# A change to a kernel

A Trainium2 kernel in raw Bass. Each change is traced through the code before it is run; then its result is given, and at the end why.

## The inputs

From the reference program:

~~~python
D_MODEL = 1024
BATCH = 1
SEQ = 512
DEPTH = 2
N_HEADS = 16
N_KV_HEADS = 2
HEAD_DIM = 64
GROUP = N_HEADS // N_KV_HEADS
ROT_DIM = HEAD_DIM // 4
ROPE_THETA = 500000.0
WINDOW = 128
BLOCK = 128
CONV_CH = D_MODEL // 2
CONV_WIDTH = 31
D_FF = -(-(8 * D_MODEL) // (3 * 256)) * 256
EPS = 1e-6
Q_W = N_HEADS * HEAD_DIM
KV_W = N_KV_HEADS * HEAD_DIM
IN_W = Q_W + 2 * KV_W + 2 * CONV_CH + 2 * D_MODEL
SPLITS = tuple(int(s) for s in np.cumsum([Q_W, KV_W, KV_W, CONV_CH, CONV_CH, D_MODEL])[:])
DEPTH_2 = 1
CHUNK = 128
RET_HEADS = 4
RET_DK = 128
RET_DV = 256
RET_QK_W = RET_HEADS * RET_DK
RET_V_W = RET_HEADS * RET_DV
SGU_GROUPS = 4
SGU_W = 1024
SGU_GW = SGU_W // SGU_GROUPS
D_FF_2 = 2816
CONV_W = 3
ROPE_BASE = 10000.0
IN_SPLITS = (RET_QK_W, RET_QK_W, RET_V_W, RET_V_W, SGU_W, SGU_W, D_MODEL, D_MODEL)
IN_W_2 = sum(IN_SPLITS)
_drawn_inputs = setup_inputs
def setup_inputs(seed=0):
    out = dict(first_inputs(seed))
    for name, value in second_inputs(seed + 1).items():
        if name != "x":
            out[name + "_2"] = value
    return out
def setup_inputs(seed=0):
    import zlib
    import numpy as np
    out = dict(_drawn_inputs(seed))
    spreads = {}
    factors = {'norm_mix': 3.009,
     'q_norm': 8.0,
     'k_norm': 8.0,
     'sinks': 18.089,
     'conv_ln_g': 3.41,
     'conv_ln_b': 3.681,
     'sgu_ln_b_2': 20.338,
     'b_spatial_2': 19.359,
     'conv_b_2': 4.06,
     'sgu_ln_g_2': 5.611,
     'g_post_mix_2': 3.79,
     'g_pre_ffn_2': 3.029,
     'g_post_ffn_2': 4.334}
    for name, (base, spread) in spreads.items():
        noise = np.random.default_rng([zlib.crc32(name.encode()), seed]).standard_normal(out[name].shape)
        drawn = base * np.exp(spread * noise) if base else spread * noise
        out[name] = __import__('jax').numpy.asarray(drawn.astype(out[name].dtype))
    for name, factor in factors.items():
        out[name] = (out[name] * factor).astype(out[name].dtype)
    return out
~~~

## The kernel

This version passes the check below. Parts that the changes do not touch are left out, as marked.

~~~python
from contextlib import ExitStack, contextmanager
import concourse.bass as bass
from concourse import mybir
import numpy as np
ALU = mybir.AluOpType
ACT = mybir.ActivationFunctionType
F32 = mybir.dt.float32
F32R = mybir.dt.float32r
P = 128
D = 1024
T = 512
KT = D // P
TB = T // P
DEPTH = 2
HEADS, KV_HEADS, HD = 16, 2, 64
QT = HEADS * HD // P
CONV_CH, TAPS = 512, 31
CT = CONV_CH // P
# ... lines 19 to 22 left out
ROT = HD // 4
RH, DK, DV = 4, 128, 256
SGU_G = 4
DWIN = T + (TB - 1) * P
CH = 2048
HALF = FT // 2 * P
TAPS_U, TAPS_KV = ((4, 6), (3,), (2, 3, 1), (2, 4)), (1, 1)
TAPS_Q = ((2, 0, 2, 4), (2, 2, 2, 4)) + 2 * ((2, 2, 3, 3),) + (QT - 4) * ((2, 2, 2, 3),)
# ... lines 31 to 35 left out
L_UG, L_KV, L_QG, L_GB, L_CO, L_OUT, L_GU, L_DOWN = 4, 2, 8, 4, 2, 4, 22, 16
L_CHUNKS = L_UG + L_KV + L_QG + L_GB + L_CO + L_OUT + L_GU + L_DOWN
S_SV, S_U, S_SGU, S_RET, S_AR, S_RO, S_OUT, S_UP, S_DOWN = 4, 4, 8, 12, 4, 4, 4, 22, 11
# ... lines 39 to 45 stand in the diff
B_GP, B_GF, B_GO, B_DL, B_G0, B_CV = 0, 8, 16, 24, 32, 40
B_N = B_CV + 8 * FT
class Loops:
# ... lines 49 to 52 left out
    def count(self, sem):
        if sem.name not in self.counts:
            self.counts[sem.name] = Count(self.eng, sem)
        return self.counts[sem.name]
    @contextmanager
    def loop(self, start, end):
# ... lines 59 to 70 left out
        for k, c in self.counts.items():
            base, n = outer.get(k, (0, 0))
            c.base, c.n = base, n + (end - start) * strides[k]
class Count:
    def __init__(self, eng, sem):
        self.eng, self.sem, self.base, self.n = eng, sem, 0, 0
    def up(self, by=1):
        self.n += by
        return by
    def skip(self, by=1):
        self.n += by
    def next(self, by=1):
        self.n += by
        return self.base + self.n
    def now(self, back=0):
        return self.base + (self.n - back)
def program(nc, W, X, CONST, PARL, PARS, ROPE1, ROPE2, SGT, DIST, GOUT, OUT, strides):
    with ExitStack() as ctx:
# ... lines 89 to 94 left out
        cst = sb("cst", [P, C_N])
        parl = sb("parl", [P, A_N])
        pars = sb("pars", [P, B_N])
        rstd = sb("rstd", [P, T])
        ssum = sb("ssum", [P, T])
        sq = sb("sq", [P, 2, T])
        tA = sb("tA", [P, T + 2])
        tB = sb("tB", [P, T + 2])
        tC = sb("tC", [P, T])
        tD = sb("tD", [P, T])
# ... lines 105 to 111 left out
        sm = sb("small", [P, 6, 8])
# ... lines 113 to 115 left out
        def phase(*tensors):
            made = []
            with ExitStack() as inner:
                for name, shape, dt in tensors:
                    made.append(inner.enter_context(nc.sbuf_tensor(name, shape, dt)))
            return made
# ... lines 122 to 125 left out
        (ga, y, apad, qh, ql, kh, kl, vh, vl, pr, pth, ptl, rope1, em) = phase(
            ("gate_a", [P, KT, T], F32), ("conv_y", [P, CT, T], F32), ("conv_in", [P, CT, PADW], F32),
            ("q_hi", [P, 2, T], F32R), ("q_lo", [P, 2, T], F32R), ("k_hi", [P, 2, T], F32R),
            ("k_lo", [P, 2, T], F32R), ("v_hi", [P, TB, 2, 192], F32R), ("v_lo", [P, TB, 2, 192], F32R),
            ("probs", [P, 2, 4, 256], F32), ("pt_hi", [P, 2, 896], F32R), ("pt_lo", [P, 2, 896], F32R),
            ("rope1", [P, 2, T], F32), ("eye_mask", [P, 512], F32R))
# ... lines 132 to 138 left out
        (us, svh, svl, sv, gtab, btab, st, _, bsp, wspr, wsph, wspl) = phase(
            ("u_gelu", [P, KT, T], F32), ("sv_hi", [P, TB, D], F32R), ("sv_lo", [P, TB, D], F32R),
            ("sv", [P, TB, D], F32), ("sgu_g", [P, D], F32), ("sgu_b", [P, D], F32),
            ("bn", [P, TB, S_SV, 6], F32), ("sgu_pad", [P, 2 * D - TB * S_SV * 6], F32),
            ("sgu_bias", [P, SGU_G, P], F32), ("w_sp", [P, SGU_G, P], F32),
            ("w_sp_hi", [P, SGU_G, P], F32R), ("w_sp_lo", [P, SGU_G, P], F32R))
# ... lines 145 to 156 stand in the diff
            ("og_lo", [P, KT, T], F32R), ("sig_ar", [P, KT, T], F32))
        z, wo = phase(("z", [P, KT, T], F32), ("w_out", [P, S_OUT, 2, CH], F32R))
        def psum(name, shape):
# ... lines 160 to 164 left out
        mi = psum("misc", [P, T])
        def sem(name):
            return ctx.enter_context(nc.semaphore(name))
# ... lines 168 to 177 left out
        s_w = sem("w_ready")
        s_mm = sem("tile_ready")
        s_half = sem("half_done")
        s_mmf = sem("tile_taken")
        s_ms = sem("misc_ready")
        s_msf = sem("misc_taken")
# ... lines 184 to 187 left out
        s_rot = sem("vector_to_pe")
# ... lines 189 to 191 left out
        s_sqv = sem("square_for_vector")
# ... lines 193 to 197 left out
        s_m = sem("max_ready")
        s_e = sem("exp_ready")
# ... lines 200 to 205 stand in the diff
        s_qn = sem("q_scale_ready")
        s_rl = sem("denominator_ready")
# ... lines 208 to 216 left out
        s_do = sem("vector_own")
        s_gel = sem("gelu_ready")
        s_og = sem("retention_ready")
        s_fin = sem("x_final")
        s_idle = sem("idle")
        s_out = sem("stored")
        s_free = sem("squares_used")
        s_gout = sem("output_scale_loaded")
# ... lines 225 to 230 stand in the diff
                (mm[0][:], mm[1][:])]
        halves = (slice(0, TH), slice(TH, T))
# ... lines 233 to 240 stand in the diff
        LEAD = TAPS - 1
        def tile(t, m, lo=0, hi=T):
# ... lines 243 to 248 left out
            return ap.bitcast(F32)
        block = ctx.enter_context(nc.Block())
# ... lines 251 to 257 stand in the diff
                            W[bass.ds(n, 1), :, 0:cols].rearrange("a p c -> (a p) c")).then_inc(s_raw[slot], 16)
            def stage(n0, pairs, cols=(CH, CH)):
                with L.loop(0, pairs) as i:
                    for c in range(2):
                        load(n0 + i * 2 + c, c, cols[c])
            e.dma_start(x[:, 0:1, :], X[:, 0:1, :]).then_inc(s_x0, 16)
            e.dma_start(pars[:], PARS[:]).then_inc(s_x0, 16)
            load(0, 0, CH // 2)
# ... lines 266 to 269 left out
            load(1, 1)
            e.dma_start(cst[:], CONST[:]).then_inc(s_cst, 16)
            with L.loop(0, DEPTH) as l:
                n = e.snap(l * L_CHUNKS)
                w_free.skip(1)
                e.wait_ge(s_in, l * (2 * KT) + KT)
                e.dma_start(parl[:], PARL[bass.ds(l, 1)].rearrange("a p c -> (a p) c")).then_inc(s_par, 16)
                e.dma_start(rope1[:], ROPE1[:]).then_inc(s_par, 16)
                load(n + 2, 0, CH // 2)
# ... lines 279 to 285 stand in the diff
            n = DEPTH * L_CHUNKS
            w_free.skip(1)
            e.wait_ge(s_mmf, DEPTH * L_MM + 2)
            sg = SGT[:, 2 * D:].rearrange("p (a g q) -> p a g q", a=2, g=SGU_G)
            for t, src in ((gtab, SGT[:, 0:D]), (btab, SGT[:, D:2 * D]), (bsp, sg[:, 0]), (wspr, sg[:, 1])):
                e.dma_start(t[:], src).then_inc(s_tab, 16)
            stage(n + 2, (S_SV + S_U + S_SGU) // 2 - 1)
            n += S_SV + S_U + S_SGU
            load(n, 0)
            load(n + 1, 1)
# ... lines 296 to 302 stand in the diff
            e.dma_start(gout, GOUT[:]).then_inc(s_gout, 16)
            load(n + 1, 1)
            stage(n + 2, S_DOWN // 2 - 1)
            load(n + S_DOWN - 1, 0)
            for j in range(2 * TB):
                b, cs = j // 2, slice(j % 2 * T, j % 2 * T + T)
                e.wait_ge(s_fin, j + 1)
# ... lines 310 to 312 left out
        def _(e):
# ... lines 314 to 316 left out
            guess, scale = L.count(s_qx), L.count(s_qn)
            e.sem_inc(s_sum, 2)
            added.skip(2)
            def add_squares():
                e.wait_ge(s_zs, zeroed.next())
                for k in range(KT):
# ... lines 323 to 325 left out
                    e.tensor_tensor(ssum[:], ssum[:], sq[:, k % 2, :], ALU.add).then_inc(s_sum, added.up())
            def q_scale():
# ... lines 328 to 336 left out
                e.tensor_tensor(r, r, t, ALU.mult).then_inc(s_qn, scale.up())
# ... lines 338 to 363 left out
        def _(e):
            L = Loops(e, "act", strides)
            whi_out, tiles, half, taken = L.count(s_whi), L.count(s_mm), L.count(s_half), L.count(s_mmf)
            raws = [L.count(s_raw[0]), L.count(s_raw[1])]
            misc_taken, fn, val, own = L.count(s_msf), L.count(s_fn), L.count(s_val), L.count(s_ao)
# ... lines 369 to 371 left out
            ogs, raw_q, means, guess, dens = (L.count(s) for s in (s_og, s_qr, s_hm, s_qx, s_rl))
            probs, em_out, sqv = L.count(s_p), L.count(s_em), L.count(s_sqv)
# ... lines 374 to 389 left out
            def inverse_root(src, dst, signal=None):
                e.activation(src, src, ACT.Ln).then_inc(s_ao, own.up())
                e.wait_ge(s_ao, own.now())
                told = signal or fn
# ... lines 394 to 430 left out
            def raw_query():
                e.wait_ge(s_mm, tiles.next())
                e.activation(sq[:, 0, :], mm[0][:], ACT.Square).then_inc(s_sqq, sqq.up())
                e.activation(ssum[:], mm[0][:], ACT.Copy, scale=parl[:, A_QN:A_QN + 1]).then_inc(s_qr, raw_q.up())
            def scale_guess():
# ... lines 436 to 438 left out
                e.activation(qs[:, 1, :], qs[:, 1, :], ACT.Exp, scale=-0.5).then_inc(s_qx, guess.up())
# ... lines 440 to 459 left out
            with L.loop(0, DEPTH) as l:
                e.preload_act_table_set(LN_EXP)
                e.wait_ge(s_msf, misc_taken.next())
                e.activation(rstd[:], ems, ACT.Ln).then_inc(s_ao, own.up())
                e.wait_ge(s_ao, own.now())
                e.activation(rstd[:], rstd[:], ACT.Exp, scale=-0.5).then_inc(s_fn, fn.up())
# ... lines 466 to 470 left out
                e.activation(sq[:, 1, :], pr[:, 0, 0:2, :].rearrange("p a b -> p (a b)"),
# ... lines 472 to 477 left out
                head_root()
                e.activation(eye, ident, ACT.Copy)
# ... lines 480 to 486 stand in the diff
                hi(vh[:, :, :, 64:128], spf[1][:, 0:T].rearrange("p (b k d) -> p b k d", b=TB, k=2))
                up_gate(1)
                e.preload_act_table_set(LN_EXP)
                for c in range(QT):
# ... lines 491 to 496 left out
                        normalise(1)
                        pt_hi(0)
# ... lines 499 to 505 stand in the diff
                    prep(c % 2)
                    taken.skip(2)
# ... lines 508 to 512 left out
                exps(QT - 1, 0)
                exps(QT - 1, 1)
# ... lines 515 to 531 left out
                for t, dst in enumerate((tA[:, 0:T], tC[:], tD[:], sq[:, 0, :])):
                    e.wait_ge(s_val, val.next())
                    e.activation(dst, y[:, t, :], ACT.Square).then_inc(s_sqq, sqq.up())
                tiles.skip(2)
                prep(0)
                e.wait_ge(s_msf, misc_taken.next())
                inverse_root(tB[:, 0:T], rstd_c)
                for t in range(CT):
                    e.wait_ge(s_val, val.next())
                    e.activation(y[:, t, :], y[:, t, :], ACT.Silu, scale=parl[:, A_LG + t:A_LG + t + 1],
                                 bias=parl[:, A_LB + t:A_LB + t + 1]).then_inc(s_ao, own.up())
# ... lines 543 to 627 left out
            for ct in range(KT):
# ... lines 629 to 636 left out
                e.activation(msgu[:, ct, :], msgu[:, ct, :], ACT.Sigmoid).then_inc(s_fn, fn.up())
            e.preload_act_table_set(LN_EXP)
            e.wait_ge(s_val, val.next())
            e.activation(sm[:, 1, :], sm[:, 0, :], ACT.Exp, scale=-1.0).then_inc(s_fn, fn.up())
# ... lines 641 to 645 left out
            def decay_table(hd):
                e.wait_ge(s_val, val.next())
                e.activation(dtab[:, hd, :], dtab[:, hd, :], ACT.Exp).then_inc(s_fn, fn.up())
# ... lines 649 to 653 left out
            def head_squares():
                misc_taken.skip(1)
                for d in range(2):
                    e.wait_ge(s_val, val.next())
                    e.activation(sq[:, d, :], (tC, tD)[d][:], ACT.Square).then_inc(s_fn, fn.up())
            def output_root():
                e.preload_act_table_set(LN_EXP)
                e.wait_ge(s_msf, misc_taken.next())
                inverse_root(sq[:, 0, :], sq[:, 1, :])
            for hd in range(RH):
                h = hd % 2
                tiles.skip(1)
                taken.skip(1)
                if hd:
                    head_squares()
                tiles.skip(1)
                taken.skip(1)
# ... lines 671 to 682 stand in the diff
                v_hi(3)
                for mb in range(TB):
                    e.wait_ge(s_val, val.next())
                    hi(rph[:, mb, :], (tC, tD)[mb % 2][:])
# ... lines 687 to 690 left out
                for m in (2 * hd, 2 * hd + 1):
                    e.activation(og[:, m, :], og[:, m, :], ACT.Silu).then_inc(s_fn, fn.up())
# ... lines 693 to 727 left out
            def square_half(src, m, hs):
                e.activation(sq[:, m % 2, hs], src[:, m, hs], ACT.Square).then_inc(s_sqv, sqv.up())
# ... lines 730 to 756 left out
            e.wait_ge(s_msf, misc_taken.next())
            inverse_root(tD[:], rstd[:])
            def gated_conv(m, c, cols=CH):
# ... lines 760 to 762 left out
                e.activation(tC[:], tC[:], ACT.Gelu_apprx_tanh).then_inc(s_fn, fn.up())
# ... lines 764 to 778 left out
            for b, pair in enumerate(rows):
                for d, bank in enumerate(pair):
                    e.wait_ge(s_mm, tiles.next())
                    e.activation((tC, tD)[d][:], bank, ACT.Square, scale=float(D) ** -0.5,
                                 accum_out=mx[:, 2 * b + d:2 * b + d + 1]).then_inc(s_sqv, sqv.up())
# ... lines 784 to 786 left out
        def _(e):
            L = Loops(e, "dve", strides)
            whi_in, w_out, tiles, taken = L.count(s_whi), L.count(s_w), L.count(s_mm), L.count(s_mmf)
            misc, misc_taken, fn, val = L.count(s_ms), L.count(s_msf), L.count(s_fn), L.count(s_val)
            in_out, sub, rot, own = L.count(s_in), L.count(s_sub), L.count(s_rot), L.count(s_do)
            zs, zero, qo, kvo, scores = (L.count(s) for s in (s_zs, s_zero, s_q, s_kv, s_s))
            mxs, ex, probs, pthi, ptlo = (L.count(s) for s in (s_m, s_e, s_p, s_pth, s_ptl))
# ... lines 794 to 800 stand in the diff
            e.sem_inc(s_do, 1)
            w_out.skip(2)
            taken.skip(2)
            own.skip(1)
            misc_taken.skip(1)
            tiles.skip(1)
            TT, TS, STT = e.tensor_tensor, e.tensor_scalar, e.scalar_tensor_tensor
            def step(ins):
                ins.then_inc(s_do, own.up())
                e.wait_ge(s_do, own.now())
            def prep(slot, cols=CH, first=0):
                e.wait_ge(s_whi, whi_in.next())
                TT(wlo[:, slot, first:cols], raw[:, slot, first:cols], r32(whi[:, slot, first:cols]),
                   ALU.subtract).then_inc(s_w, w_out.up())
            def prep_out(c):
                e.wait_ge(s_whi, whi_in.next())
                TT(wo[:, c, 1, :], raw[:, c % 2, :], r32(wo[:, c, 0, :]), ALU.subtract).then_inc(s_w, w_out.up())
            def take(dst, bank, op_in=None):
                e.wait_ge(s_mm, tiles.next())
                TT(dst, mm[bank][:], rstd[:] if op_in is None else op_in, ALU.mult).then_inc(s_mmf, taken.up())
            def mean_square(n, dst):
                e.wait_ge(s_ms, misc.next())
                TS(dst, mi[:], 1.0 / n, EPS, ALU.mult, ALU.add).then_inc(s_msf, misc_taken.up())
            def input_norm(dst, zero=True):
                mean_square(D, dst)
                if zero:
                    e.memset(ssum[:], 0.0).then_inc(s_zs, zs.up())
                e.wait_ge(s_fn, fn.next())
            def lo(dst, src, hi_, out=None):
                e.wait_ge(s_fn, fn.next())
                told = out or sub
                TT(dst, src, r32(hi_), ALU.subtract).then_inc(told.sem, told.up())
            def in_lo(m, g):
                e.wait_ge(s_fn, fn.next())
                STT(tile(xl, m), tile(x, m), g, r32(tile(xh, m)), ALU.mult, ALU.subtract).then_inc(s_in, in_out.up())
# ... lines 836 to 872 left out
            with L.loop(0, DEPTH) as l:
                input_norm(ems, zero=False)
                at, tapped = [0], [0] * CT
                e.wait_ge(s_zero, zero.next(5))
                e.wait_ge(s_par, par.next(32))
                kraw = pr[:, 0, 0:2, :].rearrange("p a b -> p (a b)")
# ... lines 879 to 885 left out
                def softmax_max(s, h):
                    e.wait_ge(s_s, scores.next())
                    if h == 0:
                        e.wait_ge(s_qn, scale.next())
# ... lines 890 to 907 left out
                def newton():
                    e.wait_ge(s_r2, r2.next())
                    e.wait_ge(s_msf, misc_taken.now())
# ... lines 911 to 913 left out
                e.wait_ge(s_do, own.now())
# ... lines 915 to 917 left out
                TS(rt[:], ob[:, 0:TB], HD * EPS / D, HD * EPS * EPS, ALU.mult, ALU.add).then_inc(s_of, o_taken.up())
# ... lines 919 to 923 left out
                take(tB[:, 0:T], 1)
# ... lines 925 to 928 left out
                e.tensor_copy(kraw, mm[0][:]).then_inc(s_mmf, taken.up())
                convolve(TAPS_KV[0])
                prep(0)
                convolve(TAPS_KV[1])
                take(vval, 1)
# ... lines 934 to 952 stand in the diff
                convolve(TAPS_U[2][2])
                take(tA[:, 0:T], 0)
# ... lines 955 to 961 left out
                take(tB[:, 0:T], 1)
                up_gate(3)
                sqq.skip(1 + QT)
                for c in range(QT):
# ... lines 966 to 980 left out
                    e.wait_ge(s_qr, raw_q.next())
                    TT(tB[:, 0:T], ssum[:], rope1[:, 0, :], ALU.mult).then_inc(s_mmf, taken.up())
                    convolve(TAPS_Q[c][2])
                    e.wait_ge(s_hs, sums.next())
                    TT(qs[:, 0, :].rearrange("p (h b) -> p h b", h=2),
# ... lines 986 to 995 stand in the diff
                    if c:
                        pt_lo(0)
# ... lines 998 to 1002 left out
                softmax_max(QT - 1, 0)
                softmax_max(QT - 1, 1)
# ... lines 1005 to 1015 left out
                e.wait_ge(s_do, own.now())
                TT(tC[:], y[:, 0, :], y[:, 1, :], ALU.add).then_inc(s_do, own.up())
# ... lines 1018 to 1023 left out
                e.wait_ge(s_do, own.now())
                TT(tC[:], tC[:], y[:, 2, :], ALU.add).then_inc(s_do, own.up())
                convolve(TAPS_B[5])
                e.wait_ge(s_do, own.now())
                TT(tC[:], tC[:], y[:, 3, :], ALU.add).then_inc(s_rot, rot.up())
                prep(1)
                e.memset(ssum[:], 0.0).then_inc(s_zs, zs.up())
                take(gb[4], 0)
                e.wait_ge(s_ms, misc.next())
                TS(tB[:, 0:T], mi[:], 1.0 / CONV_CH, None, ALU.mult).then_inc(s_msf, misc_taken.up())
                e.wait_ge(s_msf, misc_taken.now())
                for t in range(CT):
                    TT(y[:, t, :], y[:, t, :], tB[:, 0:T], ALU.subtract).then_inc(s_val, val.up())
# ... lines 1037 to 1144 left out
            for ct in range(KT):
# ... lines 1146 to 1151 left out
                TT(tD[:], tA[:, 0:T], us[:, ct, :], ALU.mult).then_inc(s_val, val.up())
# ... lines 1153 to 1175 left out
            STT(lg[:], pz, -2.0, tmp, ALU.mult, ALU.add).then_inc(s_do, own.up())
# ... lines 1177 to 1189 left out
            def v_take(b):
                tiles.skip(1)
                e.wait_ge(s_fn, fn.next())
                STT(rvl[:, b, :], mm[b % 2][:, 0:DV], rt[:, b:b + 1], r32(rvh[:, b, :]),
                    ALU.mult, ALU.subtract).then_inc(s_mmf, taken.up())
# ... lines 1195 to 1204 stand in the diff
                e.wait_ge(s_ms, misc.next())
                TS(sq[:, 1, :], mi[:], 1.0 / DV, None, ALU.mult).then_inc(s_msf, misc_taken.up())
                e.wait_ge(s_msf, misc_taken.now())
                TT(tC[:], tC[:], sq[:, 1, :], ALU.subtract).then_inc(s_val, val.up())
                TT(tD[:], tD[:], sq[:, 1, :], ALU.subtract).then_inc(s_val, val.up())
                e.wait_ge(s_fn, fn.next(2))
                TT(sq[:, 0, :], sq[:, 0, :], sq[:, 1, :], ALU.add).then_inc(s_rot, rot.up())
            def gate_output(hd):
                e.wait_ge(s_fn, fn.next())
                for t in (tC, tD):
                    TT(t[:], t[:], sq[:, 1, :], ALU.mult).then_inc(s_do, own.up())
                for d, t in ((0, tC), (1, tD)):
                    e.wait_ge(s_do, own.now(1 - d))
                    m = 2 * hd + d
                    TT(og[:, m, :], t[:], og[:, m, :], ALU.mult).then_inc(s_og, ogs.up())
            for hd in range(RH):
                h = hd % 2
                k_scale = float(DK) ** -0.5
                take(tA[:, 0:T], 0)
                turn_a(rqs, tA, 1.0)
                if hd:
                    centre()
                take(tB[:, 0:T], 1)
                turn_a(rks, tB, k_scale)
                if hd:
                    mean_square(DV, sq[:, 0, :])
# ... lines 1231 to 1239 stand in the diff
                for mb in range(TB + 1):
                    if mb < TB:
# ... lines 1242 to 1245 left out
                        TT((tC, tD)[mb % 2][:], spf[mb // 2][:, T * (mb % 2):T * (mb % 2) + T],
                           dtab[:, hd, win:win + T], ALU.mult).then_inc(s_val, val.up())
                    if mb:
                        lo(rpl[:, mb - 1, :], (tC, tD)[(mb - 1) % 2][:], rph[:, mb - 1, :])
                take(og[:, 2 * hd, :], 0)
                prep(1 - h)
                take(og[:, 2 * hd + 1, :], 1)
                prep(h)
                e.wait_ge(s_fn, fn.next(2))
                for t in TABLES_DURING.get(hd, ()):
                    decay_table(t)
                e.wait_ge(s_o, o_in.next())
                e.tensor_copy(tC[:], ob[:]).then_inc(s_do, own.up())
# ... lines 1259 to 1264 stand in the diff
            mean_square(DV, sq[:, 0, :])
            prep(0)
            gate_output(RH - 1)
            for m in range(2):
                lo(ogl[:, m, :], og[:, m, :], ogh[:, m, :])
            e.wait_ge(s_fn, fn.next(2))
            def ret_gate(m, c, d):
                lo(tile(ogl, m), tile(og, m), tile(ogh, m))
# ... lines 1273 to 1282 left out
            for m in range(KT):
                take(tA[:, 0:T], m % 2, ar[:, m, :])
                e.wait_ge(s_mmf, taken.now())
                TT(tD[:], tA[:, 0:T], msgu[:, m, :], ALU.add).then_inc(s_val, val.up())
# ... lines 1287 to 1294 left out
            def add_square(m, hs):
                e.wait_ge(s_sqv, sqv.next())
                e.wait_ge(s_do, own.now())
                return TT(ssum[:, hs], ssum[:, hs], sq[:, m % 2, hs], ALU.add)
            def add_one(m, hs):
                add_square(m, hs).then_inc(s_do, own.up())
            def half_norm(hs):
                e.wait_ge(s_ms, misc.next())
                TS(tD[:, hs], mi[:, hs], 1.0 / D, EPS, ALU.mult, ALU.add).then_inc(s_msf, misc_taken.up())
                e.memset(ssum[:, hs], 0.0).then_inc(s_do, own.up())
# ... lines 1305 to 1351 left out
            def gated_conv(m, b0, c, cols=CH, banks=(mm[0][:], mm[1][:])):
                for hf, src, dst in ((0, tA, tC), (4, tB, tD)):
                    e.wait_ge(s_mm, tiles.next())
                    TT(src[:, 1:T + 1], banks[hf // 4], rstd[:], ALU.mult).then_inc(s_mmf, taken.up())
# ... lines 1356 to 1359 left out
                    if hf:
                        last.then_inc(s_do, own.up())
                    else:
                        last.then_inc(s_val, val.up())
                e.wait_ge(s_do, own.now())
                e.wait_ge(s_fn, fn.next())
                TT(tD[:], tC[:], tD[:], ALU.mult).then_inc(s_val, val.up())
# ... lines 1367 to 1379 left out
            for b, pair in enumerate(rows):
                for d, bank in enumerate(pair):
                    cs = slice(d * T, d * T + T)
                    e.wait_ge(s_sqv, sqv.next())
# ... lines 1384 to 1386 left out
                    TT(zr[:, b, cs], bank, gout[:, cs], ALU.mult).then_inc(s_do, own.up())
                e.wait_ge(s_fn, fn.next())
                e.wait_ge(s_do, own.now())
                for d in range(2):
                    cs = slice(d * T, d * T + T)
                    STT(zr[:, b, cs], zr[:, b, cs], rt[:, b:b + 1], xr[:, b, cs],
                        ALU.mult, ALU.add).then_inc(s_fin, fin.up())
        @block.tensor
        def _(e):
            L = Loops(e, "pe", strides)
            w_in, tiles, half, taken = L.count(s_w), L.count(s_mm), L.count(s_half), L.count(s_mmf)
# ... lines 1398 to 1404 stand in the diff
            added.skip(2)
            MM = e.matmul
# ... lines 1407 to 1410 left out
            def product(bank, slot, at, hi_, lo_, ks, ready=None, first=True, last=True):
                for j, k in enumerate(ks):
# ... lines 1413 to 1418 left out
            def out_tile(bank, slot, at, hi_, lo_, n_k, ready=None):
                e.wait_ge(s_mmf, taken.next())
                product(bank, slot, at, hi_, lo_, range(n_k), ready).then_inc(s_mm, tiles.up())
            def small(lhs, rhs, src=None):
                if src is not None:
                    e.wait_ge(src.sem, src.next())
                e.wait_ge(s_msf, misc_taken.next())
                MM(mi[:], lhs, rhs, start=True, stop=True).then_inc(s_ms, misc.up())
# ... lines 1427 to 1430 left out
            def first_pair():
                e.wait_ge(s_w, w_in.next())
                out_tile(0, 0, 0, xh, xl, KT, inp)
                e.wait_ge(s_w, w_in.next())
# ... lines 1435 to 1441 left out
                e.wait_ge(s_w, w_in.next())
                for d in range(2):
                    out_tile(d, 1, KT * d, xh, xl, KT)
            def pair(hi_, lo_, ready=None, norm=False):
                for c in range(2):
                    e.wait_ge(s_w, w_in.next())
# ... lines 1448 to 1486 left out
            def head_sums():
# ... lines 1488 to 1490 left out
                ins.then_inc(s_hs, sums.up())
# ... lines 1492 to 1510 left out
            with L.loop(0, DEPTH) as l:
                first_pair()
                e.wait_ge(s_w, w_in.next())
                out_tile(0, 0, 0, xh, xl, KT)
                e.wait_ge(s_w, w_in.next())
                out_tile(1, 1, 0, xh, xl, KT)
                small(bd, sq[:, 1, :], sqq)
# ... lines 1518 to 1524 stand in the diff
                for kv in range(2):
                    sel = cst[:, C_SEL + kv * P:C_SEL + (kv + 1) * P]
                    ins = MM(spf[0][:, kv * T:(kv + 1) * T], sel,
                             pr[:, 0, 2:4, :].rearrange("p a b -> p (a b)"), start=True, stop=True)
                ins.then_inc(s_s, scores.up())
                for b in range(TB):
                    ins = e.transpose(spf[1][:, b * P:(b + 1) * P],
                                      pr[:, 1, b // 2, (b % 2) * P:(b % 2) * P + P], ident)
                ins.then_inc(s_s, scores.up())
                out_tile(1, 1, KT, xh, xl, KT)
                for c in range(QT):
                    e.wait_ge(s_w, w_in.next())
                    out_tile(0, c % 2, 0, xh, xl, KT)
                    e.wait_ge(s_mmf, taken.next())
                    product(1, c % 2, KT, xh, xl, range(KT // 2), last=False)
# ... lines 1540 to 1546 stand in the diff
                    if c:
                        weigh(c - 1, 0)
                    attend(c)
                    if c:
                        weigh(c - 1, 1)
                e.wait_ge(s_w, w_in.next())
# ... lines 1553 to 1558 left out
                e.wait_ge(s_w, w_in.next())
# ... lines 1560 to 1563 left out
                e.wait_ge(s_w, w_in.next())
# ... lines 1565 to 1567 left out
                e.wait_ge(s_w, w_in.next())
# ... lines 1569 to 1574 left out
                for m in range(KT):
                    if m % 4 == 0:
                        e.wait_ge(s_w, w_in.next())
# ... lines 1578 to 1595 left out
            e.wait_ge(s_w, w_in.next(2))
# ... lines 1597 to 1605 left out
            e.wait_ge(s_w, w_in.next())
            for b in range(TB):
                token_major(1, b % 2, b)
            with L.loop(1, S_SV // 2):
                for c in range(2):
                    e.wait_ge(s_w, w_in.next())
# ... lines 1612 to 1616 left out
            for ct in range(KT):
# ... lines 1618 to 1622 left out
                if ct % 2 == 0:
                    e.wait_ge(s_w, w_in.next())
# ... lines 1625 to 1628 left out
            def retain(hd):
                h = hd % 2
                e.wait_ge(s_w, w_in.next())
                out_tile(0, h, 0, xh, xl, KT)
                if hd:
                    small(ones, sq[:, 0, :], rot)
                out_tile(1, h, KT, xh, xl, KT)
                if hd:
# ... lines 1637 to 1645 stand in the diff
                for mb in range(TB):
                    cs = slice(mb * P, (mb + 1) * P)
                    mm3(spf[mb // 2][:, T * (mb % 2):T * (mb % 2) + T], rkh[:, cs], rkl[:, cs],
                                      rqh[:], rql[:], True, True).then_inc(s_s, scores.up())
                e.wait_ge(s_w, w_in.next())
# ... lines 1651 to 1653 left out
                for d, dst in ((0, ob[:]), (1, spf[0][:, 0:T])):
# ... lines 1655 to 1661 left out
            e.wait_ge(s_w, w_in.next())
# ... lines 1663 to 1666 left out
            e.wait_ge(s_w, w_in.next())
# ... lines 1668 to 1681 left out
            def small_half(hs):
                e.wait_ge(s_rot, rot.next())
                e.wait_ge(s_msf, misc_taken.next())
                MM(mi[:, hs], ones, ssum[:, hs], start=True, stop=True).then_inc(s_ms, misc.up())
            first, second = halves
            for hs in halves:
                for m in range(KT):
                    if hs is first and m % 2 == 0:
                        e.wait_ge(s_w, w_in.next())
# ... lines 1691 to 1719 left out
            for b, (left, right) in enumerate(rows):
                if b == 2:
                    e.wait_ge(s_msf, misc_taken.next())
# ... lines 1723 to 1742 left out
            for c in range(last - 1):
                e.wait_ge(s_w, w_in.next())
# ... lines 1745 to 1747 left out
                ins.then_inc(s_half, half.up())
            e.wait_ge(s_w, w_in.next())
# ... lines 1750 to 1752 left out
            e.wait_ge(s_w, w_in.next())
# ... lines 1754 to 1760 left out
def constants():
    c = np.zeros((P, C_N), np.float32)
    c[:, C_ID:C_ID + P] = np.eye(P)
# ... lines 1764 to 1780 stand in the diff
    return c
def rope_tables(theta, rot, width):
    half = rot // 2
    inv = (np.float32(theta) ** (-np.arange(0, rot, 2, dtype=np.float32) / np.float32(rot))).astype(np.float32)
    ang = (np.arange(T, dtype=np.float32)[:, None] * inv[None, :]).astype(np.float32)
    t = np.zeros((P, 2, T), np.float32)
# ... lines 1787 to 1795 stand in the diff
    return np.stack([np.maximum(d, 0), np.maximum(-d, 0)], 1).astype(np.float32)
def kernel(**inputs):
    import concourse.bacc as bacc
    from concourse.bass_utils import run_bass_kernel_spmd as run
    a = {k: np.asarray(v) for k, v in inputs.items()}
    W = np.zeros((N_CHUNKS, P, CH), np.float32)
    at = [0]
# ... lines 1803 to 1822 left out
    parl = np.zeros((DEPTH, P, A_N), np.float32)
# ... lines 1824 to 1828 left out
    for l in range(DEPTH):
# ... lines 1830 to 1845 left out
        p[:, A_KN] = np.tile(a["k_norm"][l], 2)
# ... lines 1847 to 1900 left out
~~~

## The check

Each version is built for the chip and then run in the instruction-level simulator with its race detector on. The run must end, and the outputs must be finite and agree with the reference within bounds. A version can fail by a data race, a semaphore race, a deadlock, NaN or inf, wrong values, a read of memory that it has not written, or a refusal by the build. The simulator fills memory that was never written with NaN and refuses most reads of bytes that still belong to an earlier tile.

## Change 1, to the kernel above

~~~diff
--- before.py
+++ after.py
@@ -39,7 +39,7 @@
 L_MM = 102
 S_CHUNKS = S_SV + S_U + S_SGU + S_RET + S_AR + S_RO + S_OUT + S_UP + S_DOWN
 N_CHUNKS = DEPTH * L_CHUNKS + S_CHUNKS
-C_ID, C_ONE, C_BD, C_ROT1, C_SEL, C_ROT2, C_MASK = 0, 128, 256, 384, 512, 768, 896
+C_ID, C_ONE, C_BD, C_SEL, C_MASK = 0, 128, 256, 384, 640
 C_N = 1152
 A_QN, A_KN, A_SINK, A_CW, A_CB, A_LG, A_LB, A_GF, A_GN = 0, 1, 2, 18, 142, 146, 150, 154, 162
 A_N = 170
@@ -145,12 +145,12 @@
         _, _, _, yh, yl = phase(
             ("u_gelu_", [P, KT, T], F32), ("sv_hi_", [P, TB, D], F32), ("sv_lo_", [P, TB, D], F32),
             ("y_hi", [P, KT, T], F32R), ("y_lo", [P, KT, T], F32R))
-        (msgu, og, dtab, rope2, rqh, rql, rkh, rkl, rvh, rvl, rph, rpl, rqs, rks) = phase(
+        (msgu, og, dtab, rope2, rqh, rql, rkh, rkl, rvh, rvl, rph, rpl, rqs, rks, rqx) = phase(
             ("msgu", [P, KT, T], F32), ("og", [P, KT, T], F32), ("decay", [P, RH, DWIN], F32),
             ("rope2", [P, 2, T], F32), ("rq_hi", [P, T], F32R), ("rq_lo", [P, T], F32R),
             ("rk_hi", [P, T], F32R), ("rk_lo", [P, T], F32R), ("rv_hi", [P, TB, DV], F32R),
             ("rv_lo", [P, TB, DV], F32R), ("rp_hi", [P, TB, T], F32R), ("rp_lo", [P, TB, T], F32R),
-            ("q_turned", [P, T], F32), ("k_turned", [P, T], F32))
+            ("q_turned", [P, T], F32), ("k_turned", [P, T], F32), ("q_swapped", [P, T], F32))
         _, _, dist = phase(("msgu_d", [P, KT, T], F32), ("og_d", [P, KT // 2, T], F32), ("dist", [P, 2, DWIN], F32))
         _, _, ogh, ogl, ar = phase(
             ("msgu_", [P, KT, T], F32), ("og_", [P, KT, T], F32), ("og_hi", [P, KT, T], F32R),
@@ -200,6 +200,8 @@
         s_p = sem("probs_ready")
         s_em = sem("eye_and_mask_ready")
         s_qr = sem("raw_q_ready")
+        s_kr = sem("scaled_k_ready")
+        s_sw = sem("halves_swapped")
         s_hs = sem("head_sums")
         s_hm = sem("head_means")
         s_qx = sem("q_scale_guess")
@@ -225,6 +227,7 @@
         s_xt = sem("x_row_bank_ready")
         s_xe = sem("x_row_bank_taken")
         rstd_c = sq[:, 1, :]
+        swapped1 = sq[:, 1, :]
         TH = T // 2
         gout = sq[:, :, :].rearrange("p a t -> p (a t)")
         rows = [(spf[0][:, 0:T], spf[0][:, T:2 * T]), (spf[1][:, 0:T], spf[1][:, T:2 * T]), (ob[:], mi[:]),
@@ -233,8 +236,6 @@
         ident = cst[:, C_ID:C_ID + P]
         ones = cst[:, C_ONE:C_ONE + P]
         bd = cst[:, C_BD:C_BD + P]
-        rot1 = cst[:, C_ROT1:C_ROT1 + P]
-        rot2 = cst[:, C_ROT2:C_ROT2 + P]
         two = cst[:, C_BD:C_BD + P:HD]
         ems, kt, kr, ks = (ga[:, k, :] for k in range(4, KT))
         eye, mask = em[:, 0:P], em[:, P:4 * P]
@@ -251,7 +252,11 @@
         @block.sync
         def _(e):
             L = Loops(e, "sp", strides)
-            w_free = L.count(s_w)
+            w_free, raw_q, k_in = L.count(s_w), L.count(s_qr), L.count(s_kr)
+            def swap_halves(dst, src, width, half):
+                for base in range(0, P, width):
+                    for to, at in ((base, base + half), (base + half, base)):
+                        e.dma_start(dst[to:to + half, :], src[at:at + half, :]).then_inc(s_sw, 16)
             def load(n, slot, cols=CH):
                 e.wait_ge(s_w, w_free.next())
                 e.dma_start(raw[:, slot, 0:cols],
@@ -279,7 +284,17 @@
                 load(n + 3, 1, CH // 2)
                 load(n + 4, 0)
                 load(n + 5, 1)
-                stage(n + (L_UG + L_KV), (L_QG + L_GB + L_CO + L_OUT + L_GU) // 2)
+                load(n + 6, 0)
+                load(n + 7, 1)
+                e.wait_ge(s_kr, k_in.next())
+                swap_halves(swapped1, pr[:, 0, 0:2, :].rearrange("p a b -> p (a b)"), HD, ROT // 2)
+                load(n + 8, 0)
+                for c in range(QT):
+                    e.wait_ge(s_qr, raw_q.next())
+                    swap_halves(swapped1, ssum[:], HD, ROT // 2)
+                    load(n + (9 + c), (c + 1) % 2)
+                load(n + (9 + QT), 1)
+                stage(n + (10 + QT), (L_UG + L_KV + L_QG + L_GB + L_CO + L_OUT + L_GU - 10 - QT) // 2)
                 stage(n + (L_CHUNKS - L_DOWN), L_DOWN // 2, (HALF, HALF))
                 load(n + L_CHUNKS, 0)
                 load(n + (L_CHUNKS + 1), 1)
@@ -296,7 +311,15 @@
             e.wait_ge(s_mmf, DEPTH * L_MM + 16 + 8 + 8 + 16 + 2)
             e.dma_start(rope2[:], ROPE2[:]).then_inc(s_tab2, 16)
             e.dma_start(dist[:], DIST[:]).then_inc(s_tab2, 16)
-            stage(n + 2, (S_RET + S_AR + S_RO + S_OUT + S_UP) // 2 - 1)
+            load(n + 2, 0)
+            load(n + 3, 1)
+            for hd in range(RH):
+                for i, (to, src) in enumerate(((rqx, tA), (ssum, tB))):
+                    e.wait_ge(s_mmf, DEPTH * L_MM + 16 + 8 + 8 + 16 + 2 + 8 * hd + i + 1)
+                    swap_halves(to[:], src[:, 0:T], DK, DK // 2)
+                for c in range(4 + 3 * hd, 7 + 3 * hd):
+                    load(n + c, c % 2)
+            stage(n + (4 + 3 * RH), (S_RET + S_AR + S_RO + S_OUT + S_UP - 4 - 3 * RH) // 2)
             n += S_RET + S_AR + S_RO + S_OUT + S_UP
             load(n, 0)
             e.wait_ge(s_free, 1)
@@ -480,7 +503,6 @@
                 e.activation(mask[:, 0:P], cst[:, C_MASK + P:C_MASK + 256], ACT.Copy)
                 e.activation(mask[:, P:384], cst[:, C_MASK:C_MASK + 256], ACT.Copy).then_inc(s_em, em_out.up())
                 up_gate(0)
-                misc_taken.skip(1)
                 e.wait_ge(s_s, scores.next())
                 hi(kh[:, :, :].rearrange("p a t -> p (a t)"), spf[0])
                 e.wait_ge(s_s, scores.next())
@@ -499,7 +521,6 @@
                     scale_guess()
                     if c:
                         pt_hi(1)
-                    misc_taken.skip(1)
                     e.wait_ge(s_val, val.next())
                     hi(qh[:, c % 2, :], tD[:])
                     tiles.skip(1)
@@ -671,12 +692,10 @@
                 if hd:
                     output_root()
                 v_hi(0)
-                misc_taken.skip(1)
                 e.wait_ge(s_val, val.next())
                 hi(rqh[:], rqs[:])
                 v_hi(1)
                 prep(h)
-                misc_taken.skip(1)
                 e.wait_ge(s_val, val.next())
                 hi(rkh[:], rks[:])
                 v_hi(2)
@@ -794,7 +813,7 @@
             r2, ogs, sqq = L.count(s_r2), L.count(s_og), L.count(s_sqq)
             raw_q, sums, means, scale, dens = (L.count(s) for s in (s_qr, s_hs, s_hm, s_qn, s_rl))
             o_in, o_taken, gate, gel, par = (L.count(s) for s in (s_o, s_of, s_ga, s_gel, s_par))
-            fin, sqv = L.count(s_fin), L.count(s_sqv)
+            fin, sqv, swaps, k_out = (L.count(s) for s in (s_fin, s_sqv, s_sw, s_kr))
             e.sem_inc(s_w, 2)
             e.sem_inc(s_mmf, 2)
             e.sem_inc(s_msf, 1)
@@ -934,19 +953,20 @@
                 e.wait_ge(s_ms, misc.next())
                 step(STT(kt, ems, HD * EPS, mi[:], ALU.mult, ALU.add))
                 TS(kt, kt, 1.0 / HD, None, ALU.mult).then_inc(s_msf, misc_taken.up())
+                e.memset(swapped1, 0.0).then_inc(s_do, own.up())
                 prep(1)
                 convolve(TAPS_U[2][0])
                 newton()
-                STT(kraw, kraw, parl[:, A_KN:A_KN + 1], kr, ALU.mult, ALU.mult).then_inc(s_rot, rot.up())
+                e.wait_ge(s_do, own.now())
+                STT(kraw, kraw, parl[:, A_KN:A_KN + 1], kr, ALU.mult, ALU.mult).then_inc(s_kr, k_out.up())
                 take(tA[:, 0:T], 0)
-                e.wait_ge(s_rot, rot.now())
+                e.wait_ge(s_kr, k_out.now())
                 TT(krot, kraw, rope1[:, 0, :], ALU.mult).then_inc(s_do, own.up())
                 convolve(TAPS_U[2][1])
                 take(tB[:, 0:T], 1)
-                e.wait_ge(s_ms, misc.next())
-                TT(tD[:], mi[:], rope1[:, 1, :], ALU.mult).then_inc(s_msf, misc_taken.up())
+                e.wait_ge(s_sw, swaps.next(64))
+                TT(tD[:], swapped1, rope1[:, 1, :], ALU.mult).then_inc(s_do, own.up())
                 e.wait_ge(s_do, own.now())
-                e.wait_ge(s_msf, misc_taken.now())
                 TT(krot, krot, tD[:], ALU.add).then_inc(s_rot, rot.up())
                 prep(0)
                 up_gate(2)
@@ -986,10 +1006,10 @@
                        ob[:, 0:8].rearrange("p (b h) -> p h b", h=2),
                        rt[:, :].rearrange("p (a b) -> p a b", a=1).broadcast_to([P, 2, TB]),
                        ALU.add).then_inc(s_hm, means.up())
-                    e.wait_ge(s_ms, misc.next())
-                    TT(tC[:], mi[:], rope1[:, 1, :], ALU.mult).then_inc(s_msf, misc_taken.up())
+                    e.wait_ge(s_sw, swaps.next(64))
+                    TT(tC[:], swapped1, rope1[:, 1, :], ALU.mult).then_inc(s_do, own.up())
                     e.wait_ge(s_mmf, taken.now())
-                    e.wait_ge(s_msf, misc_taken.now())
+                    e.wait_ge(s_do, own.now())
                     if c:
                         e.wait_ge(s_q, qo.now())
                     TT(tD[:], tB[:, 0:T], tC[:], ALU.add).then_inc(s_val, val.up())
@@ -1195,10 +1215,10 @@
             def turn_a(dst, src, scale):
                 e.wait_ge(s_mmf, taken.now())
                 STT(dst[:], src[:, 0:T], scale, rope2[:, 0, :], ALU.mult, ALU.mult).then_inc(s_do, own.up())
-            def turn_b(dst, src, scale, dst_hi, dst_lo):
-                e.wait_ge(s_ms, misc.next())
-                STT(src[:, 0:T], mi[:], scale, rope2[:, 1, :], ALU.mult, ALU.mult).then_inc(s_msf, misc_taken.up())
-                e.wait_ge(s_msf, misc_taken.now())
+            def turn_b(dst, src, swap, scale, dst_hi, dst_lo):
+                e.wait_ge(s_sw, swaps.next(32))
+                STT(src[:, 0:T], swap[:], scale, rope2[:, 1, :], ALU.mult, ALU.mult).then_inc(s_do, own.up())
+                e.wait_ge(s_do, own.now())
                 TT(dst[:], dst[:], src[:, 0:T], ALU.add).then_inc(s_val, val.up())
                 lo(dst_lo[:], dst[:], dst_hi[:], qo)
             def centre():
@@ -1231,9 +1251,9 @@
                     gate_output(hd - 1)
                     e.wait_ge(s_og, ogs.now())
                 v_take(0)
-                turn_b(rqs, tA, 1.0, rqh, rql)
+                turn_b(rqs, tA, rqx, 1.0, rqh, rql)
                 v_take(1)
-                turn_b(rks, tB, k_scale, rkh, rkl)
+                turn_b(rks, tB, ssum, k_scale, rkh, rkl)
                 prep(h)
                 v_take(2)
                 v_take(3)
@@ -1259,6 +1279,7 @@
                 e.wait_ge(s_o, o_in.next())
                 step(e.tensor_copy(tD[:], spf[0][:, 0:T]))
                 TT(sq[:, 0, :], tC[:], tD[:], ALU.add).then_inc(s_rot, rot.up())
+            e.memset(ssum[:], 0.0).then_inc(s_do, own.up())
             take(ar[:, 0, :], 0)
             centre()
             take(ar[:, 1, :], 1)
@@ -1398,7 +1419,7 @@
             misc, misc_taken, inp, sub, rot = (L.count(s) for s in (s_ms, s_msf, s_in, s_sub, s_rot))
             sqq, added, q_in, kv_in, scores = (L.count(s) for s in (s_sqq, s_sum, s_q, s_kv, s_s))
             probs, pt, ptlo, o_out = (L.count(s) for s in (s_p, s_pt, s_ptl, s_o))
-            raw_q, sums, em_in = (L.count(s) for s in (s_qr, s_hs, s_em))
+            sums, em_in = L.count(s_hs), L.count(s_em)
             e.sem_inc(s_mm, 1)
             w_in.skip(2)
             tiles.skip(1)
@@ -1518,7 +1539,6 @@
                 e.wait_ge(s_w, w_in.next())
                 out_tile(0, 0, 0, xh, xl, KT)
                 out_tile(1, 0, KT, xh, xl, KT)
-                small(rot1, pr[:, 0, 0:2, :].rearrange("p a b -> p (a b)"), rot)
                 e.wait_ge(s_w, w_in.next())
                 out_tile(0, 1, 0, xh, xl, KT)
                 e.wait_ge(s_rot, rot.next())
@@ -1540,7 +1560,6 @@
                     if c:
                         turn(0)
                     head_sums()
-                    small(rot1, ssum[:], raw_q)
                     if c:
                         turn(1)
                     product(1, c % 2, KT + KT // 2, xh, xl, range(KT // 2, KT), first=False).then_inc(s_mm, tiles.up())
@@ -1637,9 +1656,7 @@
                     small(ones, sq[:, 0, :], rot)
                 e.wait_ge(s_w, w_in.next())
                 token_major(1 - h, 0, 0)
-                small(rot2, tA[:, 0:T])
                 token_major(1 - h, 1, 1)
-                small(rot2, tB[:, 0:T])
                 token_major(1 - h, 0, 2)
                 token_major(1 - h, 1, 3)
                 e.wait_ge(s_q, q_in.next(2))
@@ -1764,17 +1781,9 @@
     c[:, C_ONE:C_ONE + P] = 1.0
     i = np.arange(P)
     c[:, C_BD:C_BD + P] = i[:, None] // HD == i[None, :] // HD
-    half = ROT // 2
-    for h in range(2):
-        for d in range(half):
-            c[h * HD + d + half, C_ROT1 + h * HD + d] = -1.0
-            c[h * HD + d, C_ROT1 + h * HD + d + half] = 1.0
     for kv in range(2):
         for d in range(P):
             c[kv * HD + d % HD, C_SEL + kv * P + d] = 1.0
-    for d in range(DK // 2):
-        c[d + DK // 2, C_ROT2 + d] = -1.0
-        c[d, C_ROT2 + d + DK // 2] = 1.0
     j = np.arange(256)
     rel = i[:, None] + P - j[None, :]
     c[:, C_MASK:C_MASK + 256] = np.where((rel >= 0) & (rel < P), 0.0, -2.0 ** 100)
@@ -1787,9 +1796,9 @@
     t[:, 0] = 1.0
     for base in range(0, P, width):
         for d in range(half):
-            for r in (base + d, base + d + half):
+            for r, sign in ((base + d, -1.0), (base + d + half, 1.0)):
                 t[r, 0] = np.cos(ang[:, d])
-                t[r, 1] = np.sin(ang[:, d])
+                t[r, 1] = np.float32(sign) * np.sin(ang[:, d])
     return t
 def distances():
     d = np.arange(DWIN)[None, :] - (TB - 1) * P - np.arange(P)[:, None]
~~~

### Trace

1. Hunks in order.
- Constants: the C_ROT1 and C_ROT2 columns go; C_SEL is 384, C_MASK is 640, C_N stays 1152.
- Phase: a new `rqx` [P, T] F32 after `rks`.
- Semaphores: s_kr and s_sw are added. `swapped1 = sq[:, 1, :]`. The names rot1 and rot2 go.
- SP: `swap_halves` does partition-block SBUF to SBUF copies, +16 on s_sw each. The loads are unrolled around the swaps in the layer and retention parts.
- ACT: four `misc_taken.skip(1)` are removed.
- DVE: a memset of swapped1; kraw signals s_kr; the reads of `mi` become reads of swapped1, rqx and ssum behind s_sw; ssum is zeroed after the retention loop.
- PE: four `small(rot…)` products and the raw_q counter are removed.
- Host: the matrices are dropped and the sign moves into the sine table.

2. Constants. C_SEL covers 384..640 and C_MASK 640..896, within 1152. The old product gave out[d] = -x[d+half] and out[d+half] = x[d]. The swap gives x[d+half] and x[d], and the table now carries -sin and +sin. Rows outside the rotary 16 of each 64 have t[r,1] = 0, and swapped1 was set to 0.0 there, so the product is 0 and no NaN enters. The values close.

3. Space and aliasing of `rqx`. Its phase in KiB is msgu 16, og 16, decay 4*896*4 B = 14, rope2 4, four rq/rk 8, rv 8, rp 16, rqs and rks 4, rqx 2, in all 88. The u_gelu phase is 64 + 8 (tables) + 8 (bn with pad) + 8 = 88. The peak does not grow from it. rqx at 86..88 lies on w_sp_lo if phases share a base. Could the first swap overwrite it too soon? That swap waits for the retention's first `take`, whose tile PE made after the spatial products, and the Trainium skill's TensorE page states that matmuls complete in program order. Closed.

4. misc counts. In a layer PE loses one k product and eight q products, DVE loses the same nine `misc_taken.up()`, and ACT loses one skip plus one per c. Per head PE loses two, DVE two (`turn_b`), ACT two. The rot pair also matches: `small(rot1, …, rot)` consumed the one increment that kraw now sends to s_kr. Closed.

5. Layer k swap: can SP be stuck? Slots go n+4 in 0, n+5 in 1, and load n+j waits for the prep of n+j-2. SP loads n+6 and n+7, which need preps n+4 and n+5. In DVE the `prep(0)` after the kraw copy is n+4 and the `prep(1)` before `newton()` is n+5, both before the STT that raises s_kr. SP then issues four DMAs (two bases, two directions, 64 counts). load n+8 needs the prep of n+6, the `prep(0)` after the s_sw wait, but the swap was issued before it. No cycle.

6. Layer k data. `e.memset(swapped1, 0.0)` follows `e.wait_ge(s_ms, misc.next())`, which covers PE's `small(bd, sq[:, 1, :], sqq)`. The STT waits `own.now()`, so the memset is done before s_kr rises. DVE reads after `swaps.next(64)`, the full sum of all four DMAs issued so far. Closed by that total.

7. q swaps. Trip c = 0: ACT writes ssum and raises s_qr, SP swaps, DVE waits 128 in all. Is the k read of swapped1 done? It feeds krot and s_rot, which PE waits for before the q tiles. Closed. Trip c = 4: the read of swapped1 gives s_do, DVE waits it, tD raises s_val, and ACT's `hi(qh…)` waits s_val; the printed ACT order puts this before the next raw query, as far as it is printed. So only one swap is outstanding at a time. At c = 7 SP loads n+16 in slot 0, then n+17 in slot 1. The stage from n+18 covers (46-18)/2 = 14 pairs, to n+46 = L_CHUNKS - L_DOWN. Loads of trip c need the prep of n+7+c, while ACT's `prep(c % 2)` at the end of trip c is n+8+c, already loaded. No cycle.

8. Retention loads. Three chunks per head. Before head hd SP has issued up to 3+3hd, needing the prep of 3hd+1, done by the previous head's closing preps. The swaps come before load 4+3hd, which needs the `prep(h)` of 3hd+2 after turn_b. For hd = 3 the loads are 13, 14, 15; the stage starts at 16 with 15 pairs and ends at 46, the section's sum. Takes per head are tA, tB, four v_take, two og: 8, matching `8 * hd + i + 1`. No cycle.

9. Retention s_sw. Each swap with DK, DK // 2 is two DMAs, 32 counts; a head makes two swaps. Take S as s_sw at the start of head 0. DVE runs take tA, `turn_a`, take tB, `turn_a`, `v_take(0)`, then `turn_b(rqs, tA, rqx, …)` with `e.wait_ge(s_sw, swaps.next(32))`, that is S+32. Does anything make the tB swap wait for the tA swap? SP issues two tA copies at s_mmf base + 1, then waits only for base + 2, raised by `take(tB[:, 0:T], 1)`. No s_sw wait stands in DVE between the two takes, and SP itself never waits s_sw.

10. So four DMAs on one semaphore may be in flight, and S+32 can be met by increments of the ssum copies. The Trainium skill's DMA page says completion is not FIFO per issuing engine and that two DMAs in flight sharing a semaphore let a partial wait pass early, with stale reads observed. Having one issuing queue does not help. DVE could then read rqx with a half not landed, and write `src[:, 0:T]`, tA, while a copy still reads it. Heads 1 to 3 have the same shape: in them `centre()` and `gate_output` add time but no s_sw wait. The second wait, S+64, is a total and sound.

11. Remaining places. The rewrite of rqx and ssum by head hd+1 follows the takes of hd+1, which follow turn_b's `e.wait_ge(s_do, own.now())`. The closing `e.memset(ssum[:], 0.0)` comes after the last read of ssum in turn_b, and gate_output's own counts are taken after it. All operands are SBUF and F32, legal for a DMA issued from SP.

12. Weighing. Layer swaps are totals and clean; loads, counts and values agree. The fault is the S+32 wait in `turn_b` for the q swap, which mixed increments from the tA and tB swaps can meet. The stale rqx read and the early overwrite of tA are its consequences, so the forecast is a semaphore race at head 0 of the retention block.

Verdict before the run: it fails with a semaphore race (chance of passing: 10 in 100).

### Result

The version failed with a semaphore race.

~~~text
SemaphoreRace: DVE (I-5087) waits for semaphore $137 halves_swapped >= 1184, which can be met by SP (I-443) (incremented it to 1168), SP (I-444) (incremented it to 1184) and also by SP (I-446) (incremented it to 1200), SP (I-447) (incremented it to 1216): on hardware the wait may pass after either.
~~~

## Trying a fix

Step 10 found it: 1184 is 1152 from the layers plus 32 in `turn_b`; I-443 and I-444 are the tA copies, I-446 and I-447 the tB copies on `halves_swapped`. A repair must count all four, as the layer swaps do, before either `turn_b` reads.

~~~diff
--- before.py
+++ after.py
@@ -1217,5 +1217,4 @@
                 STT(dst[:], src[:, 0:T], scale, rope2[:, 0, :], ALU.mult, ALU.mult).then_inc(s_do, own.up())
             def turn_b(dst, src, swap, scale, dst_hi, dst_lo):
-                e.wait_ge(s_sw, swaps.next(32))
                 STT(src[:, 0:T], swap[:], scale, rope2[:, 1, :], ALU.mult, ALU.mult).then_inc(s_do, own.up())
                 e.wait_ge(s_do, own.now())
@@ -1252,4 +1251,5 @@
                     e.wait_ge(s_og, ogs.now())
                 v_take(0)
+                e.wait_ge(s_sw, swaps.next(64))
                 turn_b(rqs, tA, rqx, 1.0, rqh, rql)
                 v_take(1)
~~~

The wait becomes 1216 in head 0 and 64 more per head, the sum of all copies issued so far. Head hd+1 copies follow its takes, hence this wait, so no extra increment can meet it. SP needs only the tB take, which precedes the wait in DVE, so no cycle appears. The remaining risk is a second fault in retention or later that the first message hid, such as in the reuse of ssum. Chance of passing: 84 in 100.

The patched version passed the check.

The run confirms the cause, and the check found no second fault behind it; the patched version was not run on a chip. The patch cures the race but adds more order than needed: the q turn now also waits for the tB copies, an overlap given up. "A repair must count all four" is too strong: a semaphore per swap would also do. "SP needs only the tB take" is false: its earlier loads wait for preps, which also come before.

## Why change 1 failed

The rule comes from the Trainium skill's DMA page: a wait on a shared semaphore proves nothing about one transfer while a later one can fill the same count. Before the change PE made both products in order, and DVE read `mi` after s_ms, each product waiting for `misc_taken`.

A chip could be harmed: the page reports stale reads for this pattern (not run).

The trace in hindsight. The forecast was right. Steps 9 and 10 decided it: no s_sw wait lies between the two swaps of a head. The recounts hold: 88 KiB in both phases, 64 and 32 counts per swap, eight takes per head, and stages that end at n+46. The patched version leaves the space, the counts, the loads and the layer swaps as they were, so its pass settles for the check the doubts closed in steps 3 to 8 and 11. Step 8 is wrong in one detail: head 0 has no previous head, so the prep of the section's chunk 1 must come before the head loop, in lines that are left out. Step 7 rested partly on the order of left-out ACT lines, where it says "as far as it is printed". Step 5 placed the preps of n+4 and n+5 although earlier lines are left out.

To carry over. When on-chip products are replaced by DMA copies that share one semaphore, find for each wait the increments that it does not count. Such an increment is safe when it is ordered after the wait, or after the increments that the wait counts. If a second copy can start with neither order in place, a partial count identifies neither copy.
